# A change to a kernel

A Trainium2 kernel in raw Bass. Each change is traced through the code before it is run; then its result is given, and at the end why.

## The inputs

From the reference program:

~~~python
D_MODEL = 1024
BATCH = 1
SEQ = 512
DEPTH = 2
H_A = 8
D_A = 64
H_I = 4
D_I = 64
TOPK_MAX = 256
H_B = 4
D_B = 64
D_FF = 2816
CONV_W = 3
PLE_DIM = 256
ROPE_THETA = 10000.0
Q_BLOCK = 128
EPS = 1e-6
W_A = H_A * D_A
W_B = H_B * 2 * D_B
N_IN = W_A + D_A + D_A + H_I * D_I + D_I + H_I + 2 * (H_B * 2 * D_B) + W_B + 2 * D_MODEL
N_MEM = 256
MIX_WIDTH = D_MODEL
N_GROUPS = 4
GROUP_WIDTH = MIX_WIDTH // N_GROUPS
CONF_WIDTH = 31
HG_HEADS = 4
HG_DK = GROUP_WIDTH // HG_HEADS
HG_DV = GROUP_WIDTH // HG_HEADS
HG_CHUNK = 64
SC_WIDTH = 3
MLA_HEADS = 4
MLA_NOPE = 64
MLA_ROPE = 32
MLA_V = GROUP_WIDTH // MLA_HEADS
MLA_Q_LORA = 256
MLA_KV_LORA = 128
ROPE_BASE = 10000.0
XA_HEADS = 4
XA_HEAD_DIM = 64
D_FF_2 = -(-8 * D_MODEL // (3 * 256)) * 256
A_COLS = 2 * GROUP_WIDTH
B_COLS = 5 * GROUP_WIDTH
C_COLS = 3 * GROUP_WIDTH
D_COLS = MLA_Q_LORA + MLA_KV_LORA + MLA_ROPE
IN_COLS = A_COLS + B_COLS + C_COLS + D_COLS
_drawn_inputs = setup_inputs
def setup_inputs(seed=0):
    out = dict(first_inputs(seed))
    for name, value in second_inputs(seed + 1).items():
        if name != "x":
            out[name + "_2"] = value
    return out
def setup_inputs(seed=0):
    import zlib
    import numpy as np
    out = dict(_drawn_inputs(seed))
    spreads = {}
    factors = {'g_qa': 5.93,
     'g_ka': 5.137,
     'g_ple_norm': 3.36,
     'g_mix_2': 4.262,
     'a_dw_b_2': 6.914,
     'a_ln_g_2': 8.0,
     'a_ln_b_2': 8.0,
     'h_onorm_g_2': 8.0,
     'c_dw_b_2': 8.0,
     'm_qa_g_2': 8.0,
     'm_kva_g_2': 8.0,
     'm_qn_g_2': 8.0,
     'm_kn_g_2': 8.0,
     'g_branch_2': 7.024,
     'g_xq_2': 8.0,
     'g_mem_2': 8.0,
     'x_qn_g_2': 8.0,
     'x_kn_g_2': 8.0,
     'g_ffn_2': 8.0}
    for name, (base, spread) in spreads.items():
        noise = np.random.default_rng([zlib.crc32(name.encode()), seed]).standard_normal(out[name].shape)
        drawn = base * np.exp(spread * noise) if base else spread * noise
        out[name] = __import__('jax').numpy.asarray(drawn.astype(out[name].dtype))
    for name, factor in factors.items():
        out[name] = (out[name] * factor).astype(out[name].dtype)
    return out
~~~

## The kernel

This version passes the check below. Parts that the changes do not touch are left out, as marked.

~~~python
import numpy as np
import concourse.bass as bass
from concourse import mybir
F32 = mybir.dt.float32
F32R = mybir.dt.float32r
I32 = mybir.dt.int32
U8 = mybir.dt.uint8
ALU = mybir.AluOpType
ACT = mybir.ActivationFunctionType
AX = mybir.AxisListType
P = 128
SEQ = 512
NT = SEQ // P
D = 1024
KC = D // P
DEPTH = 2
FF = 2816
FC = FF // P
EPS = 1e-6
MEM = 256
RING = 2
PARTS = 3
# ... lines 23 to 37 left out
    for base in (qb, kb):
# ... lines 39 to 42 left out
    for base in (ga, gb):
# ... lines 44 to 46 left out
N_PROJ = len(tiles_first())
# ... lines 48 to 56 left out
def pack_first(w_in, w_branch_a, w_branch_b, w_out, w_up, w_down, w_ple_gate, w_ple_proj):
    out = []
    for l in range(DEPTH):
        tiles = []
        for name, cols in tiles_first():
# ... lines 62 to 66 left out
        for c in range(KC):
            cols = list(range(c * P, c * P + P))
# ... lines 69 to 87 left out
class Names:
    def __init__(self):
        self.at, self.n = {}, 0
    def add(self, name, width):
# ... lines 92 to 126 left out
N_PROJ2 = len(tiles_second())
# ... lines 128 to 132 left out
        for cols in tiles_second():
# ... lines 134 to 248 left out
class Weights:
    def __init__(self, sem, raw, high, low, dram, total):
        self.sem, self.raw, self.high, self.low, self.dram, self.total = sem, raw, high, low, dram, total
        self.loaded = self.highs = self.lows = self.used = 0
    def load(self, sp, layer, upto):
        while self.loaded < min(upto, self.total):
            t = self.loaded
            if t >= RING:
                sp.wait_ge(self.sem("tile_low"), t - RING + 1)
            src = self.dram[bass.ds(layer, 1), t, :, :].rearrange("a p n -> (a p) n")
            sp.dma_start(self.raw[:, t % RING, :], src).then_inc(self.sem(f"tile_in_{t % RING}"), 16)
            self.loaded += 1
    def split_high(self, act, upto):
        while self.highs < min(upto, self.total):
            t = self.highs
            act.wait_ge(self.sem(f"tile_in_{t % RING}"), 16 * (t // RING + 1))
            if t >= PARTS:
                act.wait_ge(self.sem("tile_done"), t - PARTS + 1)
            act.activation(self.high[:, t % PARTS, :], self.raw[:, t % RING, :], ACT.Copy).then_inc(self.sem("tile_high"), 1)
            self.highs += 1
    def split_low(self, pool, upto):
        while self.lows < min(upto, self.total):
            t = self.lows
            pool.wait_ge(self.sem("tile_high"), t + 1)
            if t >= PARTS:
                pool.wait_ge(self.sem("tile_done"), t - PARTS + 1)
            pool.tensor_tensor(self.low[:, t % PARTS, :], self.raw[:, t % RING, :], self.high[:, t % PARTS, :].bitcast(F32),
                               ALU.subtract).then_inc(self.sem("tile_low"), 1)
            self.lows += 1
    def next(self, pe):
# ... lines 279 to 281 left out
        return self.high[:, t % PARTS, :], self.low[:, t % PARTS, :]
def product(pe, acc, lhs, rhs, first, last):
    pe.matmul(acc, lhs[0], rhs[1], start=first, stop=False)
    pe.matmul(acc, lhs[1], rhs[0], start=False, stop=False)
    return pe.matmul(acc, lhs[0], rhs[0], start=False, stop=last)
def part(pair, *index):
    return pair[0][index], pair[1][index]
class Norms:
    def __init__(self, sem, items, roots, banks, eps):
        self.sem, self.items, self.roots, self.banks, self.eps = sem, items, roots, banks, eps
        self.ends, n = [], 0
        for it in items:
            n += len(it["x"])
            self.ends.append(n)
        self.total = n
        self.splits = [(n_, o, hl) for n_, (o, hl) in enumerate((o, hl) for it in items for o, hl in
                                                              zip(it["out"], it.get("parts") or [None] * len(it["out"]))) if hl]
    def act(self, act, after_squares=None):
        sem, n = self.sem, 0
# ... lines 301 to 307 stand in the diff
                           scale=1.0 / it["features"], bias=self.eps[0:p, :]).then_inc(sem("norm_root"), 1)
        for i, it in enumerate(self.items):
            for x, sq in zip(it["x"], it["squares"]):
                act.activation(sq, x, ACT.Square).then_inc(sem("norm_square"), 1)
# ... lines 312 to 316 left out
        root(len(self.items) - 1)
        for n_, o, hl in self.splits:
            act.wait_ge(sem("norm_out"), n_ + 1)
            act.activation(hl[0], o, ACT.Copy).then_inc(sem("norm_high"), 1)
    def pe(self, pe):
        sem, n = self.sem, 0
# ... lines 323 to 342 stand in the diff
            dve.reciprocal(r, r).then_inc(sem("norm_rstd"), 1)
# ... lines 344 to 354 stand in the diff
        return nc.alloc_sbuf_tensor(name, shape, dt)
    def twin(name, at, shape):
        return nc.alloc_sbuf_tensor_at(name, shape, F32R, offset=at)
# ... lines 358 to 360 left out
    raw = sb("raw", [P, RING, D])
    high = sb("high", [P, PARTS, D], F32R)
    low = sb("low", [P, PARTS, D], F32R)
# ... lines 364 to 369 left out
    PT = sb("PT", [P, 2, NT, SEQ])
# ... lines 371 to 380 left out
    banks = [nc.alloc_psum_tensor(f"bank{i}", [P, SEQ], F32) for i in range(8)]
# ... lines 382 to 385 left out
        a, _ = FIRST_SMALL.at[name]
        return small[:, a + i:a + i + n]
    def s2(name, i=0, n=1):
        a, _ = SECOND_SMALL.at[name]
        return small[:, a + i:a + i + n]
    eps = cst("eps")
    X, U = 0, 8
    HID = 24
    def wide(first, n=4):
        return S[:, first:first + n, :].rearrange("p a n -> p (a n)")
    def x_item(gain):
        return dict(x=xs, out=[tmp[:, c, :] for c in range(KC)], gain=gain, ones=cst("ones"), features=D,
                    squares=[tmp[:, c, :] for c in range(KC)], parts=[pair(U + c, U + KC + c) for c in range(KC)])
    def norms(items):
        return Norms(sem, items, [tmp[:, 8, :], tmp[:, 9, :]], [banks[7], banks[6]], eps)
    def x_norm(gain):
        return norms([x_item(gain)])
    def pair(high_slot, low_slot):
        return R[high_slot][:, :], R[low_slot][:, :]
    xs = [S[:, X + c, :] for c in range(KC)]
# ... lines 406 to 414 stand in the diff
                  neg_lambda=None):
        N = heads * NT
# ... lines 417 to 419 left out
        with nc.Block() as block:
            @block.sync
            def _(sp):
                weights.load(sp, layer, prefetch)
# ... lines 424 to 486 left out
            def _(dve):
                for step in range(N + 1):
                    if step < N:
                        n = step
                        h, i = unit(n)
                        for m in range(maps):
                            s = n * maps + m
                            dve.wait_ge(sem("scored"), s + 1)
                            if bias:
                                if s >= 4:
                                    dve.wait_ge(sem("exp_done"), s - 3)
                                dve.tensor_tensor_reduce(tmp[:, LOGIT + s % 4, 0:width(i)], banks[s % 4][:, 0:width(i)], bias(i),
                                                         1.0, 2 * MASKED, ALU.add, ALU.max, stat[:, 0, s:s + 1]).then_inc(sem("max_ready"), 1)
# ... lines 500 to 504 left out
                    if 0 <= n:
# ... lines 506 to 509 left out
                        if maps == 2:
# ... lines 511 to 516 left out
                            dve.scalar_tensor_tensor(tmp[:, PROB + n % 2, 0:width(i)], tmp[:, E + s % 4, 0:width(i)], stat[:, 3, s:s + 1],
                                                     tmp[:, E + (s + 1) % 4, 0:width(i)], ALU.mult, ALU.add).then_inc(sem("prob_ready"), 1)
# ... lines 519 to 534 left out
    with nc.Block() as block:
        @block.sync
        def _(sp):
            sp.dma_start(S[:, X:X + KC, :], x_in).then_inc(sem("load_x"), 16)
            sp.dma_start(const[:, :], const_in).then_inc(sem("load_const"), 16)
            sp.dma_start(tmp[:, 0:2, :].rearrange("p a n -> p (a n)"), masks_in).then_inc(sem("load_masks"), 16)
            sp.wait_ge(sem("load_x"), 16)
            sp.wait_ge(sem("load_const"), 16)
# ... lines 543 to 549 left out
    O_HIGH, O_LOW, MIX_HIGH, MIX_LOW, PLE = 16, 24, 8, 32, 24
    LAM_S, LAM_E, NEG_LAM, SUB_GAIN = 0, 2, 4, 5
    def first_project(layer, weights):
        norm = x_norm([s1("g_mix", c) for c in range(KC)])
        rope = ([(QI, None), (QI + 1, None), (KI, None)] + [(QA + c, "g_qa") for c in range(4)] + [(KA, "g_ka")]
                + [(QB + c, "g_qb") for c in range(4)] + [(KB + c, "g_kb") for c in range(4)])
        NR = len(rope)
# ... lines 557 to 563 left out
        with nc.Block() as block:
            @block.sync
            def _(sp):
                sp.dma_start(small[:, 0:FIRST_SMALL.n], small1[bass.ds(layer, 1), :, :].rearrange("a p n -> (a p) n")).then_inc(sem("load_small"), 16)
                weights.load(sp, layer, N_PROJ + PARTS)
# ... lines 569 to 579 stand in the diff
                        pe.wait_ge(sem("sin_done"), j)
                        pe.wait_ge(sem("head_root"), j)
                    pe.matmul(banks[2][:, :], cst("rot"), tmp[:, XG + j % 2, :], start=True, stop=True).then_inc(sem("rotated"), 1)
# ... lines 583 to 591 left out
                for j in range(NR + 1):
                    if j < NR:
# ... lines 594 to 596 left out
                    if j == 2:
                        w = weights.next(pe)
                        for i in range(NT):
                            for k in range(KC):
                                mm = product(pe, banks[6][:, i * 68:i * 68 + 68], part(u_all[k], slice(None), slice(i * P, i * P + P)),
# ... lines 602 to 605 left out
                acc = [banks[0], banks[1], banks[6], banks[7]]
                pe.wait_ge(sem("square_ready"), NR)
# ... lines 608 to 622 left out
            def _(act):
# ... lines 624 to 640 left out
                for j in range(NR + 1):
                    if j < NR:
                        weights.split_high(act, tile_of(j) + 3)
# ... lines 644 to 658 left out
                for t in range(NR + 1, NR + 5):
                    act.wait_ge(sem("tile_done"), t)
                    weights.split_high(act, t + 3)
                act.wait_ge(sem("tile_done"), NR + 5)
# ... lines 663 to 672 stand in the diff
                for m, (a, b) in enumerate((("lam_q1", "lam_k1"), ("lam_q2", "lam_k2"))):
                    dve.tensor_tensor_reduce(tmp[:, 9, 64 * m:64 * m + 64], s1(a, 0, 64), s1(b, 0, 64), 1.0, 0.0, ALU.mult, ALU.add,
                                             col[:, LAM_S + m:LAM_S + m + 1]).then_inc(sem("lambda_sums"), 1)
                norm.dve(dve)
                dve.wait_ge(sem("lambda_exp"), 1)
                dve.scalar_tensor_tensor(col[:, NEG_LAM:NEG_LAM + 1], col[:, LAM_E + 1:LAM_E + 2], s1("lam_init"), col[:, LAM_E:LAM_E + 1],
                                         ALU.subtract, ALU.subtract).then_inc(sem("small_done"), 1)
# ... lines 680 to 696 left out
                def index_sum(n):
# ... lines 698 to 704 left out
                    else:
                        dve.wait_ge(sem("index_sum"), n)
                        dve.scalar_tensor_tensor(selbias[:, i, 0:L], RELU[n % 2][:, 0:L], wi[:, i, h:h + 1], selbias[:, i, 0:L],
                                                 ALU.mult, ALU.add).then_inc(sem("index_sum"), 1)
# ... lines 709 to 729 left out
                todo = [(i, r) for i in range(1, NT) for r in range(ROUNDS)]
                at = 0
                for j in range(1, NR + 1):
# ... lines 733 to 739 stand in the diff
                            if todo[at - 1][1] == ROUNDS - 1:
                                select_bias(todo[at - 1][0])
                while at < len(todo):
# ... lines 743 to 747 left out
            def _(pool):
                weights.split_low(pool, 3)
                norm.pool(pool)
                for j in range(NR + 1):
                    if j < NR:
                        weights.split_low(pool, tile_of(j) + 3)
# ... lines 754 to 757 left out
                    if j >= 1:
# ... lines 759 to 762 left out
                        pool.tensor_tensor(T3[(j - 1) % 2], tmp[:, T1 + (j - 1) % 2, :], tmp[:, T2 + (j - 1) % 2, :], ALU.add).then_inc(sem("sum_done"), 1)
                    if j >= 8 and j % 4 == 0:
                        i = (j - 4) // 4
                        pool.wait_ge(sem("index_sum"), 4 * i)
# ... lines 767 to 773 stand in the diff
                           squares=[tmp[:, h, :]], parts=[pair(O_HIGH + 4 + h, O_LOW + 4 + h)]) for h in range(4)])
        base = weights.used
        def mix_low(dve, c):
            dve.wait_ge(sem("mix_high"), c + 1)
            dve.tensor_tensor(R[MIX_LOW + c][:, :], tmp[:, 6 + c % 2, :], R[MIX_HIGH + c][:, :].bitcast(F32), ALU.subtract).then_inc(sem("mix_low"), 1)
        with nc.Block() as block:
            @block.sync
            def _(sp):
                weights.load(sp, layer, base + 2 * KC + PARTS)
            @block.tensor
            def _(pe):
                norm.pe(pe)
                pe.wait_ge(sem("oa_low"), 4)
                norm.parts_ready(pe)
# ... lines 788 to 797 left out
                for c in range(KC):
                    if c >= 2:
                        pe.wait_ge(sem("x_added"), c - 1)
                    dense(pe, weights, banks[4 + c % 2][:, :], [pair(MIX_HIGH + k, MIX_LOW + k) for k in range(KC)])
            @block.scalar
            def _(act):
                for k in range(4):
                    act.activation(R[O_HIGH + k][:, :], S[:, OA + k, :], ACT.Copy).then_inc(sem("oa_high"), 1)
                norm.act(act, lambda: weights.split_high(act, base + 3))
                for c in range(KC):
                    act.wait_ge(sem("mix_ready"), c + 1)
                    act.activation(R[MIX_HIGH + c][:, :], tmp[:, 6 + c % 2, :], ACT.Copy).then_inc(sem("mix_high"), 1)
# ... lines 810 to 816 stand in the diff
                for c in range(KC):
                    dve.wait_ge(sem("tile_done"), base + c + 1)
                    if c >= 2:
# ... lines 820 to 826 left out
                for c in range(KC):
                    dve.wait_ge(sem("tile_done"), base + KC + c + 1)
                    dve.tensor_tensor(S[:, X + c, :], S[:, X + c, :], banks[4 + c % 2][:, :], ALU.add).then_inc(sem("x_added"), 1)
            @block.gpsimd
            def _(pool):
                for k in range(4):
                    pool.wait_ge(sem("oa_high"), k + 1)
                    pool.tensor_tensor(R[O_LOW + k][:, :], S[:, OA + k, :], R[O_HIGH + k][:, :].bitcast(F32), ALU.subtract).then_inc(sem("oa_low"), 1)
                norm.pool(pool)
                weights.split_low(pool, base + 3)
                for c in range(KC):
                    pool.wait_ge(sem("gated"), 2 * (c + 1))
                    if c >= 2:
# ... lines 840 to 846 stand in the diff
            if c >= 2:
                pe.wait_ge(sem("x_added"), c - 1)
            for n, (a, b) in enumerate(K_SPLIT):
                dense(pe, weights, banks[4 + c % 2][:, :], hidden[a:b], first=(n == 0), last=(n == 2))
    def add_down(dve, base):
        for c in range(KC):
            dve.wait_ge(sem("tile_done"), base + 2 * FC + 3 * (c + 1))
# ... lines 854 to 870 stand in the diff
        with nc.Block() as block:
            @block.sync
            def _(sp):
                weights.load(sp, layer, base + 2 * FC + 3 * KC + PARTS)
# ... lines 875 to 882 stand in the diff
            def _(act):
                norm.act(act, lambda: weights.split_high(act, base + 3))
                act.wait_ge(sem("pads"), 1)
                def hidden_high(g):
                    act.wait_ge(sem("hidden"), g + 1)
                    act.activation(hidden[g][0], tmp[:, 6 + g % 2, :], ACT.Copy).then_inc(sem("hidden_high"), 1)
                def gelu(g):
                    act.wait_ge(sem("conv"), 6 * (g + 1) - 1)
                    if g >= 2:
                        act.wait_ge(sem("hidden"), g - 1)
                    act.activation(tmp[:, 4 + g % 2, :], tmp[:, 2 * (g % 2), :], ACT.Gelu_apprx_tanh).then_inc(sem("gelu"), 1)
                for g in range(FC):
                    for v in range(2):
                        s = 2 * g + v
                        weights.split_high(act, base + s + 3)
# ... lines 898 to 911 left out
            def _(dve):
                dve.memset(padded_t[:, :, :], 0.0).then_inc(sem("pads"), 1)
                norm.dve(dve)
                for g in range(FC):
                    if g >= 2:
                        dve.wait_ge(sem("hidden"), g - 1)
                    for tap in range(3):
                        for v in range(2):
                            s, ch = 2 * g + v, v * FC + g
                            o = tmp[:, s % 4, :]
                            if tap == 0:
                                dve.wait_ge(sem("up_ready"), s + 1)
                                ins = dve.tensor_scalar(o, banks[s % 4][:, :], s1("conv_w", 2 * 2 * FC + ch), s1("conv_b", ch), ALU.mult, ALU.add)
# ... lines 925 to 927 left out
                            ins = dve.scalar_tensor_tensor(o, padded_t[:, s % 4, 15 - tap:15 - tap + SEQ],
                                                           s1("conv_w", (2 - tap) * 2 * FC + ch), o, ALU.mult, ALU.add)
                            ins.then_inc(sem("conv"), 1)
                    dve.wait_ge(sem("conv"), 6 * g + 2)
                    dve.sem_inc(sem("pair_read"), 1)
                    if g >= 2:
                        hidden_low(dve, g - 2)
                hidden_low(dve, FC - 2)
                hidden_low(dve, FC - 1)
                add_down(dve, base)
            @block.gpsimd
            def _(pool):
# ... lines 940 to 952 stand in the diff
        base = weights.used
        with nc.Block() as block:
            @block.sync
            def _(sp):
                sp.dma_start(S[:, PLE:PLE + 2, :], p_in[bass.ds(layer, 1), :, :, :].rearrange("a p c n -> (a p) c n")).then_inc(sem("load_p"), 16)
                weights.load(sp, layer, FIRST_TILES)
            @block.tensor
            def _(pe):
                norm.pe(pe)
                norm.parts_ready(pe)
# ... lines 963 to 997 left out
            def _(pool):
                for k in range(2):
                    pool.wait_ge(sem("p_high"), k + 1)
                    pool.tensor_tensor(R[PLE + 4 + k][:, :], S[:, PLE + k, :], R[PLE + 2 + k][:, :].bitcast(F32), ALU.subtract).then_inc(sem("p_low"), 1)
                weights.split_low(pool, base + 3)
                norm.pool(pool)
                for c in range(KC):
                    weights.split_low(pool, base + c + 1 + c // 4 + 3)
                    pool.wait_ge(sem("ple_product"), c + 1)
                    pool.tensor_tensor(S[:, X + c, :], S[:, X + c, :], tmp[:, 2 + c % 2, :], ALU.add).then_inc(sem("x_added"), 1)
    causal_width = lambda i: P * (i + 1)
    with nc.Fori(0, layers) as layer:
        weights = Weights(sem, raw, high, low, w1, {1: N_PROJ, 2: N_PROJ, 3: N_PROJ + 2 * KC, 4: FIRST_TILES - KC - 2}.get(stop, FIRST_TILES))
# ... lines 1011 to 1027 left out
    with nc.Block() as block:
        @block.sync
        def _(sp):
            sp.dma_start(tmp[:, 4:5, :].bitcast(I32), pos_in).then_inc(sem("load_pos"), 16)
# ... lines 1032 to 1060 left out
    Y = 8
    KS, B, QL, KL = 16, 20, (GC, Z), (GB, A)
    G_MAX, G_DIF, G_EXP, G_SUM, G_INV, LOW, ONE_LOW = 0, 4, 12, 20, 24, 28, 32
    def second_project(layer, weights):
        norm = x_norm([s2("g_mix", c) for c in range(KC)])
# ... lines 1066 to 1068 left out
        with nc.Block() as block:
            @block.sync
            def _(sp):
                sp.dma_start(small[:, 0:SECOND_SMALL.n], small2[bass.ds(layer, 1), :, :].rearrange("a p n -> (a p) n")).then_inc(sem("load_small"), 16)
                weights.load(sp, layer, N_PROJ2 + PARTS)
# ... lines 1074 to 1084 stand in the diff
                eng.wait_ge(sem("tile_done"), j + 1)
                o = S[lo:p, slot, ::-1] if reverse else S[lo:p, slot, :]
                return o, banks[j % 4][lo:p, :]
            @block.scalar
            def _(act):
                act.wait_ge(sem("load_small"), 16)
                norm.act(act, lambda: weights.split_high(act, 3))
# ... lines 1092 to 1099 stand in the diff
                norm.dve(dve)
                for j in range(1, len(chunks), 2):
                    dve.tensor_copy(*evacuated(dve, j)).then_inc(sem("evac_dve"), 1)
            @block.gpsimd
            def _(pool):
                weights.split_low(pool, 3)
                norm.pool(pool)
                for n, src in enumerate((Q4, Q4 + 1, V4, V4 + 1)):
                    j = 4 + n
# ... lines 1109 to 1115 stand in the diff
        with nc.Block() as block:
            @block.scalar
            def _(act):
                for c in range(2):
                    act.activation(tmp[:, c, :], S[:, GA + c, :], ACT.Sigmoid).then_inc(sem("gate_ready"), 1)
                for c in range(2):
                    act.wait_ge(sem("centered"), c + 1)
                    act.activation(tmp[:, 6 + c, :], tmp[:, 4 + c, :], ACT.Square).then_inc(sem("norm_square"), 1)
                act.wait_ge(sem("norm_summed"), 1)
# ... lines 1125 to 1129 left out
            def _(dve):
# ... lines 1131 to 1155 left out
                for c in range(2):
                    dve.scalar_tensor_tensor(tmp[:, 4 + c, :], banks[0][:, :], -1.0 / 256, tmp[:, 2 + c, :], ALU.mult, ALU.add).then_inc(sem("centered"), 1)
# ... lines 1158 to 1164 left out
            def _(pe):
# ... lines 1166 to 1169 left out
                for c in range(2):
                    pe.wait_ge(sem("norm_square"), c + 1)
                    mm = pe.matmul(banks[1][:, :], cst("ones"), tmp[:, 6 + c, :], start=(c == 0), stop=(c == 1))
                mm.then_inc(sem("norm_summed"), 1)
        sem.stage_end()
    LATENT = [pair(44 + n, 47 + n) for n in range(3)]
    def second_scan(layer, weights):
# ... lines 1177 to 1187 left out
        with nc.Block() as block:
# ... lines 1189 to 1225 left out
            def _(dve):
# ... lines 1227 to 1244 left out
                for c in range(4):
                    dve.tensor_scalar(S[:, Z + c, :], S[:, QL[0] + c, :], col[:, LOW + c:LOW + c + 1], 1.0, ALU.mult, ALU.add).then_inc(sem("forget_num"), 1)
# ... lines 1247 to 1252 left out
                for c in range(4):
                    for b in range(NT):
                        r = slice(b * P, b * P + P)
                        dve.tensor_tensor_scan(S[:, B + c, r], cst("ones"), S[:, Z + c, r], 0.0, ALU.mult, ALU.add).then_inc(sem("summed"), 1)
                dve.wait_ge(sem("summed"), 16)
                def args(lv):
# ... lines 1259 to 1262 left out
                    if lv <= NL:
# ... lines 1264 to 1269 left out
                        dve.tensor_tensor(aq, b[:, :, m:2 * m], mid, ALU.subtract).then_inc(sem("args"), 1)
                        dve.tensor_tensor(ak, mid, b[:, :, 0:m], ALU.subtract).then_inc(sem("args"), 1)
                    else:
                        b = wide(B).rearrange("p (n m) -> p n m", m=P)
                        dve.tensor_tensor(a.rearrange("p (n m) -> p n m", m=P), b[:, :, P - 1:P].to_broadcast([P, 16, P]), b,
                                          ALU.subtract).then_inc(sem("args"), 2)
# ... lines 1276 to 1288 left out
                def masked_copies(lv):
                    for hd in range(8):
                        n_ = 8 * lv + hd
                        dve.wait_ge(sem("a_scored"), n_ + 1)
                        if lv == 0:
                            dve.wait_ge(sem("zeroed"), 1)
                        else:
                            dve.wait_ge(sem("a_copied"), n_ - 7)
                        mk = (lv - 1) % (NL + 1)
                        mask = masks[:, mk * P:mk * P + P].unsqueeze(1).to_broadcast([P, NT, P])
                        dve.copy_predicated(PTf[:, hd, :].rearrange("p (b t) -> p b t", b=NT), mask,
                                            banks[n_ % 4][:, :].rearrange("p (b t) -> p b t", b=NT)).then_inc(sem("a_copied"), 1)
# ... lines 1301 to 1312 left out
                for c in range(2):
                    dve.wait_ge(sem("scan_out"), 3 + c)
                    dve.tensor_tensor(S[:, Y + 2 + c, :], S[:, Z + c, :], S[:, Z + 2 + c, ::-1], ALU.add).then_inc(sem("both"), 1)
# ... lines 1316 to 1392 left out
        items = [dict(x=[S[:, Y + 2 + c, :]], out=[S[:, Y + 2 + c, :]], gain=[s2("onorm", c)], ones=cst("heads"), features=64,
                      squares=[tmp[:, c, :]]) for c in range(2)]
        items += [dict(x=[S[:, CQ + c, :] for c in range(2)], out=[S[:, CQ + c, :] for c in range(2)], gain=[s2("qa_g", c) for c in range(2)],
                       ones=cst("ones"), features=256, squares=[tmp[:, 2 + c, :] for c in range(2)], parts=LATENT[0:2]),
                  dict(x=[S[:, CKV, :]], out=[S[:, CKV, :]], gain=[s2("kva_g")], ones=cst("ones"), features=P,
                       squares=[tmp[:, 4, :]], parts=LATENT[2:3])]
        norm = norms(items)
# ... lines 1400 to 1417 left out
    def second_latent(layer, weights):
        base = weights.used
        jobs = [("q", h) for h in range(4)] + [("k", h) for h in range(4)]
        ROWS = slice(0, 96)
        rot = const[ROWS, CONST.at["rot_mla"][0]:CONST.at["rot_mla"][1]]
        cos, sin = cst("cos")[ROWS, :], cst("sin")[ROWS, :]
        XG, SQ, RS, T1, T2 = 0, 2, 4, 6, 8
        with nc.Block() as block:
            @block.sync
            def _(sp):
                weights.load(sp, layer, base + 2 + PARTS)
            @block.tensor
            def _(pe):
                wq = weights.next(pe)
                wkv = weights.next(pe)
                for j in range(len(jobs) + 1):
# ... lines 1434 to 1448 left out
                    if j >= 1:
# ... lines 1450 to 1455 left out
                        pe.matmul(banks[3][ROWS, :], cst("ones")[ROWS, 0:96], tmp[ROWS, SQ + n % 2, :], start=True, stop=True).then_inc(sem("head_sum"), 1)
# ... lines 1457 to 1505 left out
            def _(pool):
                weights.split_low(pool, base + 2)
                for j in range(len(jobs)):
# ... lines 1509 to 1514 left out
                    pool.tensor_tensor(PT[ROWS, 1, j % 2, :], tmp[ROWS, T1 + j % 2, :], tmp[ROWS, T2 + j % 2, :], ALU.add).then_inc(sem("sum_done"), 1)
        sem.stage_end()
    def second_out(layer, weights):
        cat = [pair(24 + c, 32 + c) for c in range(KC)]
        norm = norms([dict(x=[S[:, Y + 2 * g + c, :] for c in range(2)], out=[tmp[:, 2 * g + c, :] for c in range(2)],
                           gain=[s2("g_branch", 2 * g + c) for c in range(2)], ones=cst("ones"), features=256,
                           squares=[tmp[:, 2 * g + c, :] for c in range(2)], parts=cat[2 * g:2 * g + 2]) for g in range(4)])
        base = weights.used
        with nc.Block() as block:
# ... lines 1524 to 1546 left out
            def _(dve):
                norm.dve(dve)
                for c in range(KC):
                    dve.wait_ge(sem("tile_done"), base + c + 1)
                    dve.tensor_tensor(S[:, X + c, :], S[:, X + c, :], banks[c % 2][:, :], ALU.add).then_inc(sem("x_added"), 1)
# ... lines 1552 to 1555 left out
    def second_cross_project(layer, weights):
        mem_parts = [tuple(R[first + c // 2][:, (c % 2) * MEM:(c % 2) * MEM + MEM] for first in (28, 32)) for c in range(KC)]
        items = [x_item([s2("g_xq", c) for c in range(KC)]),
                 dict(x=[memx(c) for c in range(KC)], out=[memx(c) for c in range(KC)], gain=[s2("g_mem", c) for c in range(KC)],
                      ones=cst("ones"), features=D, squares=[PT[:, 0, c // 2, (c % 2) * MEM:(c % 2) * MEM + MEM] for c in range(KC)],
                      parts=mem_parts)]
        norm = norms(items)
        base = weights.used
        qk = [(36 + c, XQ + c, SEQ, "x_qn") for c in range(2)] + [(38 + c, XK + c, MEM, "x_kn") for c in range(2)]
        with nc.Block() as block:
            @block.sync
            def _(sp):
                sp.dma_start(S[:, MEMX:MEMX + 4, :].rearrange("p a (b n) -> p (a b) n", b=2), mem_in).then_inc(sem("load_mem"), 16)
# ... lines 1569 to 1605 left out
        heads = norms([dict(x=[S[:, raw_, 0:w]], out=[S[:, o, 0:w]], gain=[s2(g)], ones=cst("heads"), features=64,
                            squares=[tmp[:, n, 0:w]]) for n, (raw_, o, w, g) in enumerate(qk)])
# ... lines 1608 to 1618 left out
    def second_cross_out(layer, weights):
        base = weights.used
        with nc.Block() as block:
# ... lines 1622 to 1630 left out
            def _(pool):
                for k in range(2):
                    pool.wait_ge(sem("o_high"), k + 1)
                    pool.tensor_tensor(R[XO + 4 + k][:, :], S[:, XO + k, :], R[XO + 2 + k][:, :].bitcast(F32), ALU.subtract).then_inc(sem("o_low"), 1)
# ... lines 1635 to 1647 left out
            def _(dve):
                for c in range(KC):
                    dve.wait_ge(sem("tile_done"), base + c // 4 + 1)
                    dve.tensor_tensor(S[:, X + c, :], S[:, X + c, :], banks[c][:, :], ALU.add).then_inc(sem("x_added"), 1)
        sem.stage_end()
    def second_ffn(layer, weights):
        norm = x_norm([s2("g_ffn", c) for c in range(KC)])
        base = weights.used
        with nc.Block() as block:
            @block.sync
            def _(sp):
                weights.load(sp, layer, SECOND_TILES)
# ... lines 1660 to 1667 stand in the diff
            def _(act):
                norm.act(act, lambda: weights.split_high(act, base + 3))
                def hidden_high(g):
                    act.wait_ge(sem("hidden"), g + 1)
                    act.activation(hidden[g][0], tmp[:, 6 + g % 2, :], ACT.Copy).then_inc(sem("hidden_high"), 1)
                for g in range(FC):
                    weights.split_high(act, base + 2 * g + 3)
                    act.wait_ge(sem("tile_done"), base + 2 * g + 1)
                    if g >= 2:
                        act.wait_ge(sem("hidden"), g - 1)
                    act.activation(tmp[:, g % 2, :], banks[2 * g % 4][:, :], ACT.Silu).then_inc(sem("silu"), 1)
                    weights.split_high(act, base + 2 * g + 4)
                    if g >= 1:
                        hidden_high(g - 1)
                weights.split_high(act, base + 2 * FC + 2)
                hidden_high(FC - 1)
                down_high(act, weights, base)
            @block.gpsimd
            def _(pool):
                weights.split_low(pool, base + 3)
# ... lines 1688 to 1690 left out
            def _(dve):
                norm.dve(dve)
                for g in range(FC):
# ... lines 1694 to 1697 left out
                    dve.tensor_tensor(tmp[:, 6 + g % 2, :], tmp[:, g % 2, :], banks[(2 * g + 1) % 4][:, :], ALU.mult).then_inc(sem("hidden"), 1)
# ... lines 1699 to 1703 left out
    if stop > 5:
        with nc.Fori(0, layers2) as layer:
            weights = Weights(sem, raw, high, low, w2, SECOND_TILES)
# ... lines 1707 to 1722 left out
    with nc.Block() as block:
        @block.sync
        def _(sp):
            sp.dma_start(out, S[:, X:X + KC, :]).then_inc(sem("store_out"), 16)
            sp.wait_ge(sem("store_out"), 16)
# ... lines 1728 to 1763 left out
~~~

## The check

Each version is built for the chip and then run in the instruction-level simulator with its race detector on. The run must end, and the outputs must be finite and agree with the reference within bounds. A version can fail by a data race, a semaphore race, a deadlock, NaN or inf, wrong values, a read of memory that it has not written, or a refusal by the build. The simulator fills memory that was never written with NaN and refuses most reads of bytes that still belong to an earlier tile.

## Change 1, to the kernel above

~~~diff
--- before.py
+++ after.py
@@ -301,7 +301,7 @@
         def root(i):
             it = self.items[i]
             p, w = it["out"][0].shape
-            act.wait_ge(sem("norm_summed"), self.ends[i])
+            act.wait_ge(sem("norm_summed"), i + 1)
             if i >= 2:
                 act.wait_ge(sem("norm_out"), self.ends[i - 2])
             act.activation(self.roots[i % 2][0:p, 0:w], self.banks[i % 2][0:p, 0:w], ACT.Sqrt,
@@ -323,20 +323,36 @@
         for i, it in enumerate(self.items):
             if i >= 2:
                 pe.wait_ge(sem("norm_root"), i - 1)
-            for j, sq in enumerate(it["squares"]):
-                p, w = sq.shape
-                pe.wait_ge(sem("norm_square"), n + 1)
-                pe.matmul(self.banks[i % 2][0:p, 0:w], it["ones"][0:p, 0:p], sq, start=(j == 0),
-                          stop=(j == len(it["x"]) - 1)).then_inc(sem("norm_summed"), 1)
-                n += 1
-    def low(self, eng, parity):
-        for m, (n_, o, hl) in enumerate(self.splits):
-            if m % 2 == parity:
-                eng.wait_ge(self.sem("norm_high"), m + 1)
-                eng.tensor_tensor(hl[1], o, hl[0].bitcast(F32), ALU.subtract).then_inc(self.sem("norm_low"), 1)
+            sq = it["squares"][0]
+            p, w = sq.shape
+            if len(it["x"]) > 1:
+                n += len(it["x"]) - 1
+                pe.wait_ge(sem("norm_added"), n)
+            else:
+                pe.wait_ge(sem("norm_square"), self.ends[i])
+            pe.matmul(self.banks[i % 2][0:p, 0:w], it["ones"][0:p, 0:p], sq, start=True, stop=True).then_inc(sem("norm_summed"), 1)
+    def low(self, eng, m):
+        n_, o, hl = self.splits[m]
+        eng.wait_ge(self.sem("norm_high"), m + 1)
+        eng.tensor_tensor(hl[1], o, hl[0].bitcast(F32), ALU.subtract).then_inc(self.sem(f"norm_low_{m % 2}"), 1)
+    def add_squares(self, dve, i):
+        sem, sq = self.sem, self.items[i]["squares"]
+        first = self.ends[i] - len(sq)
+        for j in range(1, len(sq)):
+            dve.wait_ge(sem("norm_square"), first + j + 1)
+            if j > 1:
+                dve.wait_ge(sem("norm_added"), self.added)
+            dve.tensor_tensor(sq[0], sq[0], sq[j], ALU.add).then_inc(sem("norm_added"), 1)
+            self.added += 1
     def dve(self, dve):
         sem = self.sem
+        self.added = n = 0
+        odd = list(range(1, len(self.splits), 2))
+        self.add_squares(dve, 0)
         for i, it in enumerate(self.items):
+            last = i + 1 == len(self.items)
+            if not last:
+                self.add_squares(dve, i + 1)
             p, w = it["out"][0].shape
             r = self.roots[i % 2][0:p, 0:w]
             dve.wait_ge(sem("norm_root"), i + 1)
@@ -344,11 +360,19 @@
             dve.wait_ge(sem("norm_rstd"), i + 1)
             for x, o, g in zip(it["x"], it["out"], it["gain"]):
                 dve.scalar_tensor_tensor(o, x, g, r, ALU.mult, ALU.mult).then_inc(sem("norm_out"), 1)
-        self.low(dve, 1)
+                n += 1
+                if last and odd and self.splits[odd[0]][0] < n - 2:
+                    self.low(dve, odd.pop(0))
+        for m in odd:
+            self.low(dve, m)
     def pool(self, pool):
-        self.low(pool, 0)
+        for m in range(0, len(self.splits), 2):
+            self.low(pool, m)
+    def part_ready(self, pe, m):
+        pe.wait_ge(self.sem(f"norm_low_{m % 2}"), m // 2 + 1)
     def parts_ready(self, pe):
-        pe.wait_ge(self.sem("norm_low"), len(self.splits))
+        for m in range(max(0, len(self.splits) - 2), len(self.splits)):
+            self.part_ready(pe, m)
 def build(nc, x_in, w1, small1, const_in, p_in, w2, small2, masks_in, mem_in, pos_in, out, stop=99, layers=DEPTH, layers2=DEPTH):
     sem = Semaphores(nc)
     def sb(name, shape, dt=F32):
@@ -406,9 +430,11 @@
     u_all = [pair(U + c, U + KC + c) for c in range(KC)]
     lows = [R[s_][:, :] for s_ in range(HID + FC, SLOTS)] + [PTR[:, i, :] for i in range(2 * NT)] + [TR[:, 8, :], TR[:, 9, :]]
     hidden = [(R[HID + g][:, :], lows[g]) for g in range(FC)]
-    def dense(pe, weights, acc, rhs, cols=P, first=True, last=True):
+    def dense(pe, weights, acc, rhs, cols=P, first=True, last=True, norm=None):
         w = weights.next(pe)
         for k, r in enumerate(rhs):
+            if norm:
+                norm.part_ready(pe, k)
             mm = product(pe, acc, part(w, slice(None), slice(k * cols, k * cols + cols)), r, first and k == 0, last and k == len(rhs) - 1)
         mm.then_inc(sem("tile_done"), 1)
     def attention(heads, maps, scale, q, k, width, bias, v, m_out, out_of, n_blocks, causal, weights, layer, prefetch,
@@ -569,11 +595,10 @@
             @block.tensor
             def _(pe):
                 norm.pe(pe)
-                norm.parts_ready(pe)
                 def project(j):
                     if j >= 2:
                         pe.wait_ge(sem("square_ready"), j - 1)
-                    dense(pe, weights, banks[j % 2][:, :], u_all)
+                    dense(pe, weights, banks[j % 2][:, :], u_all, norm=norm if j == 0 else None)
                 def rotate(j):
                     pe.wait_ge(sem("square_ready"), j + 1)
                     if j >= 1:
@@ -663,10 +688,10 @@
                 for i, bank in enumerate([banks[0], banks[1], banks[6], banks[7]]):
                     act.activation(S[:, VB[i], :], bank[:, :], ACT.Copy).then_inc(sem("vb_evac"), 1)
                 for j in range(2 * KC):
-                    weights.split_high(act, NR + 5 + j + 3)
+                    weights.split_high(act, min(NR + 5 + j + 3, N_PROJ + 2))
                     act.wait_ge(sem("tile_done"), NR + 5 + j + 1)
                     act.activation(S[:, GATE + j, :], banks[j % 2][:, :], ACT.Sigmoid).then_inc(sem("gate_ready"), 1)
-                weights.split_high(act, N_PROJ + 3)
+                weights.split_high(act, N_PROJ + 2)
             @block.vector
             def _(dve):
                 dve.wait_ge(sem("load_small"), 16)
@@ -733,7 +758,7 @@
                     rope_rest(j - 1)
                     if 4 <= j < 4 + len(IDX):
                         index_sum(j - 4)
-                    for _ in range(4):
+                    for _ in range(2):
                         if at < len(todo) and j - 4 >= 4 * todo[at][0] + 1:
                             select_round(*todo[at])
                             at += 1
@@ -767,7 +792,7 @@
                         v = selbias[:, i, i * P:i * P + P]
                         pool.affine_select(out=v, in_=v, compare_op=ALU.is_ge, fill=FILL, base=0, pattern=[[-1, P]],
                                            channel_multiplier=1).then_inc(sem("index_masked"), 1)
-                weights.split_low(pool, N_PROJ + 3)
+                weights.split_low(pool, N_PROJ + 2)
         sem.stage_end()
     def first_mix(layer, weights):
         norm = norms([dict(x=[S[:, OB + h, :]], out=[S[:, OB + h, :]], gain=[col[:, SUB_GAIN:SUB_GAIN + 1]], ones=cst("ones"), features=P,
@@ -810,7 +835,7 @@
                     weights.split_high(act, base + c + 4)
                 for c in range(KC):
                     act.wait_ge(sem("tile_done"), base + KC + c + 1)
-                    weights.split_high(act, base + KC + c + 4)
+                    weights.split_high(act, min(base + KC + c + 4, base + 2 * KC + 2))
             @block.vector
             def _(dve):
                 norm.dve(dve)
@@ -840,7 +865,7 @@
                         pool.wait_ge(sem("mix_low"), c - 1)
                     pool.tensor_tensor(tmp[:, 6 + c % 2, :], tmp[:, 2 + c % 2, :], tmp[:, 4 + c % 2, :], ALU.add).then_inc(sem("mix_ready"), 1)
                     weights.split_low(pool, base + c + 4)
-                weights.split_low(pool, base + 2 * KC + 3)
+                weights.split_low(pool, base + 2 * KC + 2)
         sem.stage_end()
     def down(pe, weights):
         for c in range(KC):
@@ -854,17 +879,17 @@
             dve.tensor_tensor(S[:, X + c, :], S[:, X + c, :], banks[4 + c % 2][:, :], ALU.add).then_inc(sem("x_added"), 1)
     def down_high(act, weights, base):
         for n in range(3 * KC):
-            weights.split_high(act, base + 2 * FC + n + 3)
+            weights.split_high(act, base + 2 * FC + min(n + 3, 3 * KC + 2))
             act.wait_ge(sem("tile_done"), base + 2 * FC + n + 1)
-        weights.split_high(act, base + 2 * FC + 3 * KC + 3)
+        weights.split_high(act, base + 2 * FC + 3 * KC + 2)
     def hidden_low(dve, g):
         dve.wait_ge(sem("hidden_high"), g + 1)
         dve.tensor_tensor(hidden[g][1], tmp[:, 6 + g % 2, :], hidden[g][0].bitcast(F32), ALU.subtract).then_inc(sem("hidden_low"), 1)
-    def up(pe, weights, reader):
+    def up(pe, weights, reader, norm):
         for s in range(2 * FC):
             if s >= 4:
                 pe.wait_ge(sem(reader), (s - 4) // 2 + 1)
-            dense(pe, weights, banks[s % 4][:, :], u_all)
+            dense(pe, weights, banks[s % 4][:, :], u_all, norm=norm if s == 0 else None)
     def first_ffn(layer, weights):
         norm = x_norm([s1("g_ffn", c) for c in range(KC)])
         base = weights.used
@@ -875,8 +900,7 @@
             @block.tensor
             def _(pe):
                 norm.pe(pe)
-                norm.parts_ready(pe)
-                up(pe, weights, "pair_read")
+                up(pe, weights, "pair_read", norm)
                 pe.wait_ge(sem("hidden_low"), FC)
                 down(pe, weights)
             @block.scalar
@@ -940,13 +964,13 @@
                 weights.split_low(pool, base + 3)
                 norm.pool(pool)
                 for g in range(FC):
-                    weights.split_low(pool, base + 2 * g + 4)
+                    weights.split_low(pool, min(base + 2 * g + 6, base + 2 * FC + 2))
                     pool.wait_ge(sem("gelu"), g + 1)
                     pool.wait_ge(sem("conv"), 6 * (g + 1))
                     if g >= 2:
                         pool.wait_ge(sem("hidden_low"), g - 1)
                     pool.tensor_tensor(tmp[:, 6 + g % 2, :], tmp[:, 4 + g % 2, :], tmp[:, 2 * (g % 2) + 1, :], ALU.mult).then_inc(sem("hidden"), 1)
-                weights.split_low(pool, base + 2 * FC + 3 * KC + 3)
+                weights.split_low(pool, base + 2 * FC + 3 * KC + 2)
         sem.stage_end()
     def first_ple(layer, weights):
         norm = x_norm([s1("g_ple", c) for c in range(KC)])
@@ -1074,11 +1098,10 @@
             @block.tensor
             def _(pe):
                 norm.pe(pe)
-                norm.parts_ready(pe)
                 for j, (slot, p, _) in enumerate(chunks):
                     if j >= 4:
                         pe.wait_ge(sem("evac_dve" if j % 2 else "evac_act"), (j - 4) // 2 + 1)
-                    dense(pe, weights, banks[j % 4][0:p, :], u_all, cols=p)
+                    dense(pe, weights, banks[j % 4][0:p, :], u_all, cols=p, norm=norm if j == 0 else None)
             def evacuated(eng, j):
                 slot, p, reverse = chunks[j]
                 lo = 64 if p == 96 else 0
@@ -1092,8 +1115,8 @@
                 for j in range(0, len(chunks), 2):
                     weights.split_high(act, j + 3)
                     act.activation(*evacuated(act, j), ACT.Copy).then_inc(sem("evac_act"), 1)
-                    weights.split_high(act, j + 4)
-                weights.split_high(act, N_PROJ2 + 3)
+                    weights.split_high(act, min(j + 4, N_PROJ2 + 2))
+                weights.split_high(act, N_PROJ2 + 2)
             @block.vector
             def _(dve):
                 dve.wait_ge(sem("load_small"), 16)
@@ -1109,7 +1132,7 @@
                     weights.split_low(pool, j + 3)
                     pool.wait_ge(sem("evac_dve" if j % 2 else "evac_act"), j // 2 + 1)
                     pool.tensor_copy(S[:, src + 2, :], S[:, src, ::-1]).then_inc(sem("reversed"), 1)
-                weights.split_low(pool, N_PROJ2 + 3)
+                weights.split_low(pool, N_PROJ2 + 2)
         sem.stage_end()
     def second_convs(layer, weights):
         PAD = 15
@@ -1660,8 +1683,7 @@
             @block.tensor
             def _(pe):
                 norm.pe(pe)
-                norm.parts_ready(pe)
-                up(pe, weights, "hidden")
+                up(pe, weights, "hidden", norm)
                 pe.wait_ge(sem("hidden_low"), FC)
                 down(pe, weights)
             @block.scalar
~~~

### Trace

1. The hunks, in order.
- `root`: the `norm_summed` wait becomes `i + 1`.
- `Norms.pe`, `low`, `add_squares`, `dve`: VectorE sums the squares into `sq[0]`; one matmul per item into `banks[7]`/`banks[6]`; new `norm_added`, `norm_low_0`, `norm_low_1`.
- `dve` tail, `pool`, `part_ready`, `parts_ready`: odd lows interleaved with `norm_out` writes; waits per parity.
- `dense`: optional `part_ready(pe, k)` per chunk.
- `first_project`: `parts_ready` removed, `norm` passed at j = 0; splits capped at `N_PROJ + 2`; select rounds 4 to 2.
- `first_mix`, `down_high`, `first_ffn`: last splits from +3 to +2; `up` takes `norm`; pool lookahead `2 * g + 4` to `2 * g + 6`, capped.
- `second_project`, `second_ffn`: the same substitutions.

2. `norm_summed`. One increment per item, and `root(i)` waits for `i + 1`. The counts agree.

3. Counting `norm_added`. PE does `n += len(it["x"]) - 1` and waits for n.
- `x_norm`: 7 adds, PE waits 7.
- `second_out`: one add per item, waits 1, 2, 3, 4.
- Items of lengths 1, 1, 2, 1: ends 1, 2, 4, 5; PE waits `norm_square` 1, 2, then `norm_added` 1, then `norm_square` 5.
- Cross projection: 7, then 14.
VectorE adds in item order and is the only incrementer. Inside `add_squares`, `norm_square >= first + j + 1` covers `sq[j]` and `sq[0]`, ScalarE's queue being strict FIFO by the Trainium skill's "PSUM — Partial Sum Buffer". `if j > 1: dve.wait_ge(sem("norm_added"), self.added)` orders each read of `sq[0]` after the previous add. At j = 1 the previous add wrote another item's buffer.

4. Squares against outputs. In `x_item`, `out` and `squares` are both `tmp[:, c, :]`. Can an output overwrite a square still being read? The chain is add, `norm_added`, matmul, `norm_summed`, root, `dve.wait_ge(sem("norm_root"), i + 1)`, and only then the outputs. All reads of the squares precede them. In `second_out` the adds of item i + 1 touch `tmp[2i+2]` and `tmp[2i+3]`, not item i's outputs. Three SBUF fp32 operands on the same partitions are legal for VectorE.

5. A cycle through the early `add_squares(dve, i + 1)`? Before the reciprocal of item i, VectorE now needs the squares of item i + 1. Lines 312 to 316 are left out; the printed `root(len(self.items) - 1)` after the loop shows the last root follows all squares. If `root(i - 1)` follows the squares of item i, then the squares of i + 1 stand behind `root(i - 1)`, which waits for `norm_out >= ends[i - 3]` and `norm_summed >= i`. The latter needs the adds of item i - 1, issued in VectorE's trip i - 2, and `norm_root >= i - 2`. All lie earlier, so the printed waits form no cycle.

6. Interleaved lows, 8 splits. `odd = [1, 3, 5, 7]`; the test is `splits[m][0] < n - 2`. In the single item of `x_norm`, low 1 issues at n = 4, low 3 at n = 6, low 5 at n = 8, low 7 after the loop. Low m waits `norm_high >= m + 1`; ScalarE issues that copy after `norm_out >= n_ + 1`, an output VectorE has already issued. ScalarE reaches the copies after the last root, which VectorE has passed too. With 16 splits in the cross projection, n runs 9 to 16 in the last item: lows 1, 3, 5, 7, 9, 11 issue at n = 9 to 14; at n = 15, 13 < 13 fails; low 13 issues at n = 16, low 15 after. For the latent items the splits have n_ = 2, 3, 4; at n = 5, 3 < 3 fails and low 1 follows the loop. Each low is issued exactly once.

7. `part_ready`. `norm_low_0` is raised only by GpSimd, `norm_low_1` only by VectorE. Part m is the (m // 2 + 1)th increment of its parity: k = 0 waits `_0 >= 1`, k = 5 `_1 >= 3`, k = 7 `_1 >= 4`. The low waited for its high, so both halves are covered. Later `dense` calls stand behind these eight waits. `parts_ready` gives `_0 >= 4`, `_1 >= 4` for 8 splits and `_1 >= 1`, `_0 >= 2` for 3; with 4 splits in `first_mix`, 2 and 2. The `j == 2` product reading `u_all` comes after `project(0)`, on the printed loop order. Two semaphores are added net; the `Semaphores` class is left out.

8. PSUM. The norm matmul now has `start=True, stop=True`, and the guard `pe.wait_ge(sem("norm_root"), i - 1)` remains. Bank 6 is written at j = 2, after `part_ready`, which implies the root has read its bank.

9. Weight ring at stage ends. Let E be the stage's last tile count. The loader runs to `E + PARTS`; tile E + 2 waits `tile_low >= E + 1`. Lows now reach E + 2, so that wait is met. Tile E + 2 goes to slot E % 2, overwriting tile E, whose low, and so whose high, is finished. It is split in the next stage: `split_high` waits `tile_in >= 16 * (t // RING + 1)` and `tile_done >= E`, already reached. The waits use counts cumulative across stages, so a load left unsplit is still waited for before its read. Whether `stage_end` drains or clears anything is left out. Tile E + 3 waits `tile_low >= E + 2`, met. In stages where a norm precedes, ScalarE splits tile E + 2 in `after_squares` and GpSimd's `split_low(base + 3)` waits for it; that needs only the DMA. At the end of a layer `min(upto, self.total)` caps all three counters alike.

10. Caps inside loops. In `first_mix` at c = 7 the cap gives `base + 18`; the last tile used is `base + 15`. In `down_high`, n + 3 peaks at 26, equal to `3 * KC + 2`, so the cap never bites. Every tile used is split.

11. The pool lookahead in `first_ffn`, with base = 0. At g, GpSimd finishes lows to tile 2g + 5 before producing `hidden` g. Low 2g + 5 needs `tile_done >= 2g + 3` and `tile_high >= 2g + 6`. Does either depend on `hidden` g?
- PE tile 2g + 2 waits `pair_read >= g`, raised in VectorE's trip g - 1. Free.
- ScalarE splits tile 2g + 5 at `base + s + 3` with s = 2g + 3, in its trip g + 1; that needs `tile_done >= 2g + 3` and a load behind low 2g + 3. Free.
- Before s = 2g + 3 ScalarE must pass whatever it runs in trips up to g and the first half of g + 1. A `hidden_high(g)` there would close a cycle. Lines 898 to 911, which place `gelu` and `hidden_high`, are left out.
VectorE's trip g + 1 runs `hidden_low(g - 1)` and waits `hidden >= g`, both earlier groups. At g = 0, low 5 needs tile 2 done, which has no `pair_read` wait. At g = 20 and 21 the cap is 46: low 45 needs `tile_done >= 43`, and tile 42 needs `pair_read >= 20`. Low 46 would need tile 43 done, and down tile 44 waits `hidden_low >= 22`; the cap keeps the pool clear of that, and the remaining lows follow the loop. The printed waits close; the unseen placement stays open.

12. Select rounds. With 2 per trip fewer run inside the loop, and `while at < len(todo)` finishes the rest in the same order. The `select_bias` test stays attached to `at`. Values are unchanged.

13. Numerics. Squares are summed in fp32 on VectorE and then across partitions by the ones matmul; only the summation order differs.

14. Weighing. No printed line yields a certain fault. The riskiest new access is PE reading `u_all[k]` while later lows are written, closed by `pe.wait_ge(self.sem(f"norm_low_{m % 2}"), m // 2 + 1)`. The largest remaining risk is a deadlock from step 11, then a race over the tile left unsplit at a stage end, both hanging on omitted lines. The version is expected to pass.

Verdict before the run: it passes the check (chance of passing: 66 in 100).

### Result

The version deadlocked.

~~~text
DeadlockException: Deadlock detected!
simulate(): machine quiescent with 5 timeline(s) still parked — deadlock:
  Core 0: PL waits for SP, SP waits for PL.
  The program has branches, so an instruction said to be still to come may never run.
  Core 0: PL is stuck at I-11515 (EventSemaphore, just after kernel.py:1538): barrier_Pool_Activation_PE_DVE_SP_gather (Sem96) is 3 and must be >= 4. SP I-9981 (Drain, just after kernel.py:259) adds 1 on each pass of its loop, and SP is stuck in that loop at I-16520; 103 more instructions would add to it.
  Core 0: SP is stuck at I-16520 (FusedRegOps, just before kernel.py:259): tile_low (Sem102) is 26 and must be >= 27. PL I-9880 (TensorTensor, kernel.py:275) adds 1 on each pass of its loop, and PL is stuck in that loop at I-11515; 109 more instructions would add to it.
  Core 0: DVE is stuck at I-11511 (EventSemaphore, just after kernel.py:1527): barrier_Pool_Activation_PE_DVE_SP_release (Sem97) is 0 and must be >= 1. PL I-9985 (EventSemaphore, just before kernel.py:248) adds 4 on each pass of its loop, and PL is stuck in that loop at I-11515; 25 more instructions would add to it.
  Core 0: PE is stuck at I-11509 (EventSemaphore): barrier_Pool_Activation_PE_DVE_SP_release (Sem97) is 0 and must be >= 1. PL I-9985 (EventSemaphore, just before kernel.py:248) adds 4 on each pass of its loop, and PL is stuck in that loop at I-11515; 25 more instructions would add to it.
  ... the rest is left out
~~~

## Trying a fix

SP is stuck at kernel.py:259 with `tile_low` at 26, needing 27, so it is loading tile 28; Pool already stands at a barrier after the `sum_done` add of `second_latent`. There base is 24: the loader runs to `base + 2 + PARTS` = 29 tiles, but `split_low(pool, base + 2)` stops at 26. The 27th low used to come from `split_low(pool, N_PROJ2 + 3)` in `second_project`; the change made it + 2. A repair that keeps this loader bound must supply that low and its high, since `split_low` waits for `tile_high`. ScalarE's splits in `second_latent` are left out, so raising Pool's bound there could wait for a missing high. A shorter load could stall `second_out`. Restoring both final bounds in `second_project` fits. The first layers' stages got past their ends; the message is cut.

~~~diff
--- before.py
+++ after.py
@@ -1117,5 +1117,5 @@
                     act.activation(*evacuated(act, j), ACT.Copy).then_inc(sem("evac_act"), 1)
                     weights.split_high(act, min(j + 4, N_PROJ2 + 2))
-                weights.split_high(act, N_PROJ2 + 2)
+                weights.split_high(act, N_PROJ2 + 3)
             @block.vector
             def _(dve):
@@ -1133,5 +1133,5 @@
                     pool.wait_ge(sem("evac_dve" if j % 2 else "evac_act"), j // 2 + 1)
                     pool.tensor_copy(S[:, src + 2, :], S[:, src, ::-1]).then_inc(sem("reversed"), 1)
-                weights.split_low(pool, N_PROJ2 + 2)
+                weights.split_low(pool, N_PROJ2 + 3)
         sem.stage_end()
     def second_convs(layer, weights):
~~~

The last split of `second_project` needs tile 26, which its loader brings, and `tile_done` 24, which PE reaches there. `tile_low` then stands at 27 before `second_latent`, so tile 28 loads, and `second_out` starts with the counts it had before the change. No buffer is added. The remaining risk is a second fault in the later stages, which this run never reached: their lookaheads and any direct use of the old norm semaphore are likely sound but partly left out. Chance of passing: 86 in 100.

The patched version passed the check.

The pass confirms that restoring the two final bounds of `second_project` cures this fault, and the check finds no second one behind it; the patched version was not run on a chip. It gives up the earlier end of splitting in that stage, so that part of the change is taken back. "A shorter load could stall `second_out`" is a guess at left-out lines; a smaller loader bound in `second_latent` remains another place to mend.

## Why change 1 failed

The rule comes from the code: `load` waits `tile_low >= t - RING + 1`, so a stage's loader needs enough low splits issued before that stage's barrier. In the passing kernel an earlier stage's surplus split covered `second_latent`. A chip would hang as well (not run): the Trainium skill's "Debugging Trainium Hangs" names unsatisfiable semaphore waits as a cause of hangs.

The trace in hindsight. Step 9 went wrong: "The loader runs to `E + PARTS`; tile E + 2 waits `tile_low >= E + 1`. Lows now reach E + 2, so that wait is met." It assumed that every stage splits two tiles past its last one, which was checked only for the stages the diff edits. No step visited `second_latent`, where the printed `weights.split_low(pool, base + 2)` reaches only that stage's E. Setting it and the stage's loader bound against the lowered `N_PROJ2 + 2` would have exposed the lost margin. The step followed the handover from `second_project` as far as tile E + 3 and stopped one tile early. Its "It is split in the next stage" is false there too: tile 26 is still without its low when Pool stands at the end of `second_latent`, since `tile_low` is 26.

Step 14 rested on step 9: it expected a pass and ranked step 11 first, although the printed bounds of `second_latent` pointed to the stall. The left-out lines of that stage kept this from being certain before the run. The patched version leaves that lookahead untouched and passes. The counts in steps 3, 6, 7, 10 and 11 hold on recount.

To carry over. When a change lowers how far one stage advances a cumulative counter, recompute for every later stage, edited or not, the highest value waited for before its barrier against the highest value reached by then.
